# A change to a kernel

A Trainium2 kernel in Tile for eight cores. Each change is traced through the code before it is run; then its result is given, and at the end why.

## The inputs

From the reference program:

~~~python
D_MODEL = 1024
BATCH = 1
SEQ = 2048
DEPTH = 1
CTX_LEN = 256
GRID_W = 64
EXPAND = 2
MIX_WIDTH = EXPAND * D_MODEL
HGRN_WIDTH = MIX_WIDTH // 2
FOURIER_WIDTH = MIX_WIDTH - HGRN_WIDTH
HGRN_HEAD_DIM = 128
HGRN_HEADS = HGRN_WIDTH // HGRN_HEAD_DIM
FOURIER_GROUPS = 4
FOURIER_GROUP_DIM = FOURIER_WIDTH // FOURIER_GROUPS
IN_WIDTH = 5 * HGRN_WIDTH + 2 * FOURIER_WIDTH
CHUNK = 32
POS_BASE = 10000.0
EPS = 1e-6
F_MIN = 1e-6
kernel_name = "hybrid_hgrn2_fnet_prefix"
F32 = jnp.float32
_drawn_inputs = setup_float32
def setup_float32(seed: int = 0) -> dict:
    key = jax.random.key(0)
    ks = jax.random.split(key, 14)
    d = D_MODEL
    nrm = lambda k, s: jax.random.normal(k, s, dtype=F32)
    return {
        "x": nrm(ks[0], (BATCH, SEQ, d)),
        "c": nrm(ks[1], (BATCH, d)),
        "ctx": nrm(ks[2], (BATCH, CTX_LEN, d)),
        "c_ctx": nrm(ks[3], (d,)),
        "norm_w": 1.0 + 0.02 * nrm(ks[4], (DEPTH, d)),
        "w_ada": 0.5 * d ** -0.5 * nrm(ks[5], (DEPTH, d, 3 * d)),
        "b_ada": 0.01 * nrm(ks[6], (DEPTH, 3 * d)),
        "w_in": d ** -0.5 * nrm(ks[7], (DEPTH, d, IN_WIDTH)),
        "lower_bounds": 1.0 + 0.1 * nrm(ks[8], (2, DEPTH, HGRN_WIDTH)),
        "hgrn_norm_w": 1.0 + 0.02 * nrm(ks[9], (DEPTH, HGRN_WIDTH)),
        "w_fourier": FOURIER_GROUP_DIM ** -0.5 * nrm(ks[10], (DEPTH, FOURIER_GROUPS, FOURIER_GROUP_DIM, FOURIER_GROUP_DIM)),
        "b_fourier": 0.01 * nrm(ks[11], (DEPTH, FOURIER_WIDTH)),
        "w_out": MIX_WIDTH ** -0.5 * nrm(ks[12], (DEPTH, MIX_WIDTH, d)),
        "final_norm_w": 1.0 + 0.02 * nrm(ks[13], (d,)),
    }
def setup_float32(seed=0):
    import zlib
    import numpy as np
    out = dict(_drawn_inputs(seed))
    spreads = {}
    factors = {'ctx': 51.148,
     'c_ctx': 64.0,
     'norm_w': 8.0,
     'b_ada': 8.0,
     'hgrn_norm_w': 27.864,
     'b_fourier': 51.017,
     'final_norm_w': 7.815}
    for name, (base, spread) in spreads.items():
        noise = np.random.default_rng([zlib.crc32(name.encode()), seed]).standard_normal(out[name].shape)
        drawn = base * np.exp(spread * noise) if base else spread * noise
        out[name] = __import__('jax').numpy.asarray(drawn.astype(out[name].dtype))
    for name, factor in factors.items():
        out[name] = (out[name] * factor).astype(out[name].dtype)
    return out
def setup_inputs():
    return {k: jnp.asarray(v).astype(jnp.bfloat16) for k, v in setup_float32(0).items()}
~~~

## The kernel

This version passes the check below. Lines that stand in the diff are not repeated here, as marked.

~~~python
import numpy as np
# ... lines 2 to 7 stand in the diff
BF = mybir.dt.bfloat16
U8 = mybir.dt.uint8
AF = mybir.ActivationFunctionType
OP = mybir.AluOpType
ALL = ("core_a", "core_b", "hbm")
G8 = [list(range(8))]
L = 2048
D = 1024
EPS = 1e-6
F_MIN = 1e-6
LEVELS = (1, 2, 4, 8, 16)
def input_shard_spec():
    return {
        "x": (None, ALL, None),
        "ctx": (None, ALL, None),
        "w_ada": (None, None, ALL),
        "b_ada": (None, ALL),
        "hgrn_norm_w": (None, ALL),
        "b_fourier": (None, ALL),
        "w_fourier": (None, ("core_a", "core_b"), None, "hbm"),
    }
def _bf(a):
    return np.ascontiguousarray(a).astype(ml_dtypes.bfloat16)
def _pos_table():
    quarter = D // 4
    omega = np.power(10000.0, -np.arange(quarter) / quarter)
    t = np.arange(L)
    row, col = (t // 64)[:, None] * omega, (t % 64)[:, None] * omega
    return np.concatenate([np.sin(row), np.cos(row), np.sin(col), np.cos(col)], -1)
def _tables():
    out = {"pos": _bf(_pos_table())}
    a = np.arange(256)
    ang = 2 * np.pi * ((a[:, None] * a[None]) % 256) / 256
    cc = np.concatenate([np.cos(ang), np.sin(ang)], 1) / 16.0
    out["chan"] = _bf(cc.reshape(2, 128, 512).transpose(1, 0, 2))
    t = np.arange(1, 1025)
    k = np.arange(0, 1025)
    ang = 2 * np.pi * ((t[:, None] * k[None]) % L) / L
    half = np.where(t == 1024, 0.5, 1.0)[:, None]
    s = 1.0 / np.sqrt(L)
    c = np.cos(ang) * half * s
    sn = np.sin(ang) * half * s
    out["cosx"] = _bf(c[:, 1024].reshape(8, 128).T)
    out["cost"] = _bf(c[:, :1024].reshape(8, 128, 1024).transpose(1, 0, 2))
    out["sint"] = _bf(sn[:, :1024].reshape(8, 128, 1024).transpose(1, 0, 2))
    out["ident"] = _bf(np.eye(128))
    i = np.arange(128)
    ms = [(i[:, None] == i[None])]
    for h in LEVELS:
        bi, bj = i[:, None] // h, i[None] // h
        ms.append((bi // 2 == bj // 2) & (bi != bj))
    m = np.stack(ms, 0).astype(np.uint8)
    out["mask"] = np.ascontiguousarray(m.transpose(1, 0, 2))
    return out
def kernel(tc, ins, outs):
    nc = tc.nc
    out = outs[0]
    tab = {k: nc.inline_tensor(v, name="tb_" + k) for k, v in _tables().items()}
    pid = nc.sync.partition_id()
    import contextlib
    with contextlib.ExitStack() as es:
        P = es.enter_context(tc.sbuf_pool(name="p", bufs=1))
        W = es.enter_context(tc.sbuf_pool(name="w", bufs=2))
        PS = es.enter_context(tc.psum_pool(name="ps", bufs=1))
        placed = []
        def sb(shape, dt, name, a=0, b=9):
            size = int(np.prod(shape[1:])) * (4 if dt == F32 else 1 if dt == U8 else 2)
            size = -(-size // 32) * 32
            busy = sorted((o, o + z) for o, z, a_, b_ in placed if not (b_ < a or b < a_))
            off = 0
            for lo, hi in busy:
                if off + size <= lo:
                    break
                off = max(off, hi)
            placed.append((off, size, a, b))
            return P.tile(shape, dt, name=name, offset=off)
        def mm(shape=(128, 512), dt=F32, tag="mm", bufs=4):
            return PS.tile(list(shape), dt, name=tag, tag=tag, bufs=bufs)
        def vap(t, off, dims, p0=0, np_=128):
            a = t[:]
            pst = a.ap[0][0]
            return bass.AP(a.tensor, a.offset + p0 * pst + off, [[pst, np_]] + [list(d) for d in dims])
        ident = sb([128, 128], BF, "ident")
        nc.sync.dma_start(ident[:], tab["ident"][:])
        xs = sb([128, 2, D], BF, "xs", 0, 0)
        nc.sync.dma_start(xs[:], ins["x"][0].rearrange("(j p) d -> p j d", p=128))
        pos = sb([128, 2, D], BF, "pos", 0, 0)
        nc.sync.dma_start(pos[:], tab["pos"][bass.ds(pid * 256, 256), :].rearrange("(j p) d -> p j d", p=128))
        cx = sb([32, D], BF, "cx", 0, 0)
        nc.sync.dma_start(cx[:], ins["ctx"][0])
        rows = sb([29, 128], BF, "rows", 0, 0)
        nc.sync.dma_start(rows[0:8, :], ins["c"][:].flatten().rearrange("(k p) -> k p", p=128))
        nc.sync.dma_start(rows[8:16, :], ins["c_ctx"][:].rearrange("(k p) -> k p", p=128))
        nc.sync.dma_start(rows[16:24, :], ins["norm_w"][:].flatten().rearrange("(k p) -> k p", p=128))
        nc.sync.dma_start(rows[24:27, :], ins["b_ada"][:].flatten().rearrange("(k p) -> k p", p=128))
        nc.sync.dma_start(rows[27:28, :], ins["hgrn_norm_w"][:])
        nc.sync.dma_start(rows[28:29, :], ins["b_fourier"][:])
        wada = sb([128, 8, 384], BF, "wada", 0, 0)
        nc.sync.dma_start(wada[:], ins["w_ada"][0].rearrange("(k p) n -> p k n", p=128))
        wi = ins["w_in"][0].rearrange("(k p) n -> p k n", p=128)
        wu = sb([128, 8, 256], BF, "wu", 0, 1)
        uoff = (pid // 2) * 256 + 5 * 1024
        nc.sync.dma_start(wu[:], wi[:, :, bass.ds(uoff, 256)])
        wfo = sb([128, 2, 128], BF, "wfo", 0, 1)
        nc.sync.dma_start(wfo[:], ins["w_fourier"][0, 0].rearrange("(k p) n -> p k n", p=128))
        chan = sb([128, 2, 512], BF, "chan", 0, 1)
        nc.sync.dma_start(chan[:], tab["chan"][:])
        wcol = {}
        for nm, j in (("zf", 1), ("zb", 2), ("v", 0), ("q", 3), ("ga", 4), ("gf", 6)):
            wcol[nm] = sb([128, 8, 128], BF, "w_" + nm, 0, 2)
            nc.sync.dma_start(wcol[nm][:], wi[:, :, bass.ds(pid * 128 + j * 1024, 128)])
        mask = sb([128, 6, 128], U8, "mask", 0, 3)
        nc.sync.dma_start(mask[:], tab["mask"][:])
        mhalf = sb([128, 2], F32, "mhalf")
        nc.gpsimd.memset(mhalf[:], -0.5)
        def rstd_of(ss, n, np_, nm):
            t = sb([128, n], F32, nm + "_m")
            nc.vector.tensor_scalar(t[:np_], ss[:np_], 1.0 / D, EPS, OP.mult, OP.add)
            r = sb([128, n], F32, nm + "_r")
# ... lines 127 to 133 stand in the diff
            nc.scalar.activation(junk[:], xp[:, j], AF.Square, accum_out=ssx[:, j:j + 1])
        rx = rstd_of(ssx, 2, 128, "rx")
        ssc = sb([128, 1], F32, "ssc")
        nc.scalar.activation(junk[:32], cx[:], AF.Square, accum_out=ssc[:32])
        rc = rstd_of(ssc, 1, 32, "rc")
        hn = sb([128, 2, D], BF, "hn", 0, 0)
        for j in range(2):
            nc.vector.tensor_scalar(hn[:, j], xp[:, j], rx[:, j:j + 1], None, OP.mult)
        hc = sb([32, D], BF, "hc", 0, 0)
        nc.vector.tensor_scalar(hc[:], cx[:], rc[:32], None, OP.mult)
        hT = sb([128, 8, 256], BF, "hT", 0, 1)
        hcT = sb([128, 8, 32], BF, "hcT", 0, 1)
        for kk in range(4):
            t = mm((128, 2, 256), BF, "tr", 2)
            for a in range(2):
                for j in range(2):
                    nc.tensor.transpose(t[:, a, j * 128:(j + 1) * 128],
                                        hn[:, j, (2 * kk + a) * 128:(2 * kk + a + 1) * 128], ident[:])
            (nc.vector.tensor_copy if kk % 2 else nc.scalar.copy)(hT[:, 2 * kk:2 * kk + 2], t[:])
        t = mm((128, 8, 32), BF, "tr", 2)
        for k in range(8):
            nc.tensor.transpose(t[:, k], hc[:, k * 128:(k + 1) * 128], ident[:32, :32])
        nc.vector.tensor_copy(hcT[:], t[:])
        t = mm((128, 32), BF, "tr", 2)
        nc.tensor.transpose(t[:, 0:29].opt() if False else vap(t, 0, [[1, 29]]), rows[:], ident[:29, :29])
        cols = sb([128, 32], F32, "cols")
        nc.vector.tensor_copy(cols[:, 0:29], t[:, 0:29])
        sig = sb([128, 16], F32, "sig", 0, 0)
        nc.scalar.activation(sig[:], cols[:, 0:16], AF.Sigmoid)
        scb = sb([128, 2, 8], BF, "scb", 0, 0)
        nc.vector.tensor_tensor(scb[:].rearrange("p a b -> p (a b)"), sig[:], cols[:, 0:16], OP.mult)
        adaT = sb([128, 6], F32, "adaT")
        pa = mm()
        for j in range(3):
            for k in range(8):
                nc.tensor.matmul(pa[:, 2 * j:2 * j + 2], lhsT=wada[:, k, j * 128:(j + 1) * 128],
                                 rhs=scb[:, :, k], start=(k == 0), stop=(k == 7))
        for j in range(3):
            nc.vector.tensor_scalar(adaT[:, 2 * j:2 * j + 2], pa[:, 2 * j:2 * j + 2],
                                    cols[:, 24 + j:25 + j], None, OP.add)
        ada = sb([128, 24, 2], F32, "ada")
        hall = sb([128, 8, 2048], BF, "hall", 0, 1)
        hcall = sb([128, 8, 256], BF, "hcall", 0, 1)
        tile_mesh_allgather_device(tc, ada[:].rearrange("p (r j) c -> p r (j c)", r=8), adaT[:],
                                   "R p f -> S p R f", replica_groups=G8)
        tile_mesh_allgather_device(tc, hcall[:], hcT[:].rearrange("p k t -> p (k t)"),
                                   "R p f -> S p R f", replica_groups=G8)
        tile_mesh_allgather_device(tc, hall[:], hT[:].rearrange("p k t -> p (k t)"),
                                   "R p f -> S p R f", replica_groups=G8)
        smul = sb([128, 8, 2], F32, "smul")
        for c in range(2):
            nc.vector.scalar_tensor_tensor(smul[:, :, c], ada[:, 8:16, c], 1.0, cols[:, 16:24], OP.add, OP.mult)
        wuT = sb([128, 2, 1024], BF, "wuT", 1, 1)
        for c in range(2):
            for kk in range(2):
                t = mm((128, 512), BF, "tr", 2)
                for a in range(4):
                    nc.tensor.transpose(t[:, a * 128:(a + 1) * 128],
                                        wu[:, kk * 4 + a, c * 128:(c + 1) * 128], ident[:])
                (nc.vector.tensor_copy if kk % 2 else nc.scalar.copy)(
                    wuT[:, c, kk * 512:(kk + 1) * 512], t[:])
        mcs = sb([128, 2, 256], BF, "mcs", 1, 1)
        for m in range(2):
            t = mm()
            for cs in range(2):
                for k in range(2):
                    nc.tensor.matmul(t[:, cs * 128:(cs + 1) * 128],
                                     lhsT=chan[:, k, cs * 256 + m * 128: cs * 256 + (m + 1) * 128],
                                     rhs=wfo[:, k], start=(k == 0), stop=(k == 1))
            nc.vector.tensor_copy(mcs[:, m], t[:, 0:256])
        wab = sb([128, 8, 256], BF, "wab", 1, 3)
        wabn = sb([128, 8, 256], BF, "wabn", 1, 3)
        for kk in range(4):
            t = mm()
            for a in range(2):
                for m in range(2):
                    nc.tensor.matmul(t[:, a * 256:(a + 1) * 256],
                                     lhsT=wuT[:, m, (2 * kk + a) * 128:(2 * kk + a + 1) * 128],
                                     rhs=mcs[:, m], start=(m == 0), stop=(m == 1))
            nc.scalar.copy(wab[:, 2 * kk:2 * kk + 2].rearrange("p a b -> p (a b)"), t[:])
# ... lines 214 to 318 stand in the diff
                nc.tensor.matmul(t[:, 0:256], lhsT=hm[:, k, f0:f0 + 128], rhs=wab[:, k], start=(k == 0), stop=False)
# ... lines 320 to 377 stand in the diff
                    lv4 = lv[:].rearrange("p (c t) -> p c t", c=4)
# ... lines 379 to 403 stand in the diff
                    nc.scalar.copy(Sh[d_][:, c], S0[d_][:])
# ... lines 405 to 411 stand in the diff
        nc.gpsimd.memset(ones[:], 1.0 / 128)
        epsc = sb([128, 1], F32, "epsc")
# ... lines 414 to 428 stand in the diff
            nc.tensor.matmul(ms[:], lhsT=ones[:], rhs=o2[:], start=True, stop=True)
            lnv = W.tile([128, 512], F32, name="lnv")
            nc.scalar.activation(lnv[:], ms[:], AF.Ln, bias=epsc[:])
# ... lines 432 to 465 stand in the diff
        gbc = sb([128, D], F32, "gbc", 5, 6)
        for n in range(2):
            t = mm()
            for a in range(4):
                k = n * 4 + a
                dg = W.tile([128, 128], BF, name="dg")
# ... lines 472 to 498 stand in the diff
~~~

## The check

Each version is built for the chip and then run in the instruction-level simulator with its race detector on. The run must end, and the outputs must be finite and agree with the reference within bounds. A version can fail by a data race, a semaphore race, a deadlock, NaN or inf, wrong values, a read of memory that it has not written, or a refusal by the build. The simulator fills memory that was never written with NaN and refuses most reads of bytes that still belong to an earlier tile. Tile gives a tile its slot at its first write; tiles of one tag take their slots in the order in which the code first writes them, while other ready work may be reordered; a deadlock over slots is found when the kernel is built.

## Change 1, to the kernel above

~~~diff
--- before.py
+++ after.py
@@ -2,6 +2,8 @@
 import ml_dtypes
 import concourse.bass as bass
 from concourse import mybir
+from concourse.libnrt import PhysicalAddress
+from concourse import replica_groups as rgs
 from concourse.kernels.custom_comms.mesh import (
     tile_mesh_allgather_device, tile_mesh_alltoall_device)
 F32 = mybir.dt.float32
@@ -127,7 +129,7 @@
             nc.gpsimd.tensor_tensor(r[:np_], t[:np_], mhalf[:np_, 0:n], OP.pow)
             return r
         junk = sb([128, D], BF, "junk", 0, 9)
-        xp = sb([128, 2, D], F32, "xp", 0, 9)
+        xp = sb([128, 2, D], BF, "xp", 0, 9)
         nc.vector.tensor_tensor(xp[:], xs[:], pos[:], OP.add)
         ssx = sb([128, 2], F32, "ssx")
         for j in range(2):
@@ -214,105 +216,121 @@
         nc.vector.tensor_copy(wabn[:, :, 0:128], wab[:, :, 0:128])
         nc.vector.tensor_scalar(wabn[:, :, 128:256], wab[:, :, 128:256], -1.0, None, OP.mult)
         hm = sb([128, 8, L], BF, "hm", 1, 3)
-        hcm = sb([128, 8, 256], BF, "hcm", 1, 1)
         hall4 = hall[:].rearrange("p r (k t) -> p r k t", k=8)
         hcall4 = hcall[:].rearrange("p r (k t) -> p r k t", k=8)
         for k in range(8):
+            nc.vector.tensor_scalar(hm[:, k].rearrange("p (r t) -> p r t", r=8), hall4[:, :, k],
+                                    smul[:, k, 0:1], ada[:, k, 0:1], OP.mult, OP.add)
+        hcm = sb([128, 8, 256], BF, "hcm", 1, 3)
+        for k in range(8):
             nc.vector.tensor_scalar(hcm[:, k].rearrange("p (r t) -> p r t", r=8), hcall4[:, :, k],
                                     smul[:, k, 1:2], ada[:, k, 1:2], OP.mult, OP.add)
-        for k in range(8):
-            nc.vector.tensor_scalar(hm[:, k].rearrange("p (r t) -> p r t", r=8), hall4[:, :, k],
-                                    smul[:, k, 0:1], ada[:, k, 0:1], OP.mult, OP.add)
-        hr = sb([128, 8, 1024], BF, "hr", 1, 3)
-        for k in range(8):
-            nc.gpsimd.tensor_copy(hr[:, k], vap(hm, k * L + L - 1, [[-1, 1024]]))
         cost = sb([128, 8, 1024], BF, "cost", 2, 4)
         nc.sync.dma_start(cost[:], tab["cost"][:])
         sint = sb([128, 8, 1024], BF, "sint", 2, 4)
         nc.sync.dma_start(sint[:], tab["sint"][:])
         cosx = sb([128, 8], BF, "cosx", 0, 4)
         nc.sync.dma_start(cosx[:], tab["cosx"][:])
-        KT = sb([128, 2, L], BF, "KT", 2, 4)
-        QT = sb([128, 2, L], BF, "QT", 2, 4)
-        qr = sb([128, L], BF, "qr", 2, 3)
-        T1 = sb([128, 2, L], F32, "T1", 2, 3)
-        kc = sb([128, 2, 256], F32, "kc", 1, 1)
-        fc = sb([128, 2, 256], F32, "fc", 1, 1)
-        for d_, nm in enumerate(("zf", "zb")):
-            t = mm()
-            for k in range(8):
-                nc.tensor.matmul(t[:, 0:256], lhsT=wcol[nm][:, k], rhs=hcm[:, k], start=(k == 0), stop=(k == 7))
-            nc.scalar.activation(kc[:, d_], t[:, 0:256], AF.Sigmoid, scale=-1.0)
-            nc.scalar.activation(fc[:, d_], t[:, 0:256], AF.Sigmoid)
-        nc.vector.tensor_scalar(fc[:], fc[:], F_MIN, None, OP.max)
-        vc = sb([128, 2, 128], BF, "vc", 1, 1)
-        t = mm()
-        for s in range(2):
-            for k in range(8):
-                nc.tensor.matmul(t[:, s * 128:(s + 1) * 128], lhsT=hcm[:, k, s * 128:(s + 1) * 128],
-                                 rhs=wcol["v"][:, k], start=(k == 0), stop=(k == 7))
-        nc.scalar.copy(vc[:].rearrange("p a b -> p (a b)"), t[:, 0:256])
-        wsc = sb([128, 2, 256], F32, "wsc", 1, 1)
-        zero = sb([128, 256], F32, "zero", 1, 1)
-        nc.gpsimd.memset(zero[:], 0.0)
-        nc.vector.memset(wsc[:, 0, 255:256], 1.0)
-        nc.vector.memset(wsc[:, 1, 0:1], 1.0)
-        nc.vector.tensor_tensor_scan(vap(wsc, 254, [[-1, 255]]), vap(fc, 255, [[-1, 255]]), zero[:, 0:255],
-                                     1.0, OP.mult, OP.add)
-        nc.vector.tensor_tensor_scan(wsc[:, 1, 1:256], fc[:, 1, 0:255], zero[:, 0:255], 1.0, OP.mult, OP.add)
-        kwc = sb([128, 2, 256], BF, "kwc", 1, 1)
-        nc.vector.tensor_tensor(kwc[:], kc[:], wsc[:], OP.mult)
-        t = mm((128, 512), BF, "tr", 2)
-        for d_ in range(2):
-            for s in range(2):
-                nc.tensor.transpose(t[:, d_ * 256 + s * 128: d_ * 256 + (s + 1) * 128],
-                                    kwc[:, d_, s * 128:(s + 1) * 128], ident[:])
-        kwT = sb([128, 512], BF, "kwT", 1, 1)
-        nc.scalar.copy(kwT[:], t[:])
+        NT = 4
+        KT = [sb([128, 2, 512], BF, f"KT{i}", 2, 4) for i in range(NT)]
+        QT = [sb([128, 2, 512], BF, f"QT{i}", 2, 4) for i in range(NT)]
+        qr = [sb([128, 512], BF, f"qr{i}", 2, 3) for i in range(NT)]
+        PW = [sb([128, 4, 128], BF, f"PW{i}", 2, 4) for i in range(NT)]
+        v = [sb([128, 4, 128], BF, f"v{i}", 2, 4) for i in range(NT)]
+        KTT = [[sb([128, 4, 128], BF, f"KTT{d_}{i}", 2, 4) for i in range(NT)] for d_ in range(2)]
+        T128 = [sb([128, 2, 4], F32, f"T128_{i}", 2, 4) for i in range(NT)]
+        sga = [sb([128, 512], BF, f"sga{i}", 2, 4) for i in range(NT)]
+        sgf = [sb([128, 512], BF, f"sgf{i}", 2, 4) for i in range(NT)]
+        ab = [sb([128, 256], BF, f"ab{j}", 2, 4) for j in range(8)]
+        tots = {}
+        bcol = sb([128, 1], F32, "bcol")
         S0 = [sb([128, 128], F32, "Sf", 1, 4), sb([128, 128], F32, "Sb", 1, 4)]
         Sh = [sb([128, 16, 128], BF, "Shf", 4, 4), sb([128, 16, 128], BF, "Shb", 4, 4)]
-        t = mm()
-        for d_ in range(2):
-            for s in range(2):
-                nc.tensor.matmul(t[:, d_ * 128:(d_ + 1) * 128],
-                                 lhsT=kwT[:, d_ * 256 + s * 128: d_ * 256 + (s + 1) * 128],
-                                 rhs=vc[:, s], start=(s == 0), stop=(s == 1))
-        nc.vector.tensor_copy(S0[0][:], t[:, 0:128])
-        nc.vector.tensor_copy(S0[1][:], t[:, 128:256])
-        NT = 4
         def proj(nm, tt):
             t = mm()
             for k in range(8):
                 nc.tensor.matmul(t[:], lhsT=wcol[nm][:, k], rhs=hm[:, k, tt * 512:(tt + 1) * 512],
                                  start=(k == 0), stop=(k == 7))
             return t
-        for tt in range(NT):
-            sl = slice(tt * 512, (tt + 1) * 512)
-            for d_, nm in enumerate(("zf", "zb")):
-                t = proj(nm, tt)
-                nc.scalar.activation(KT[:, d_, sl], t[:], AF.Sigmoid, scale=-1.0)
-                nc.scalar.activation(T1[:, d_, sl], t[:], AF.Sigmoid)
-                nc.vector.tensor_scalar(T1[:, d_, sl], T1[:, d_, sl], F_MIN, None, OP.max)
-        for tt in range(NT):
-            sl = slice(tt * 512, (tt + 1) * 512)
-            nc.scalar.activation(qr[:, sl], proj("q", tt)[:], AF.Silu)
-        v = sb([128, 16, 128], BF, "v", 2, 4)
-        for tt in range(NT):
+        def do_z(tt, d_):
+            if d_ == 0:
+                tots[tt, 1] = W.tile([128, 2, 512], F32, name="T1", bufs=2)
+            T1 = tots[tt, 1]
+            t = proj(("zf", "zb")[d_], tt)
+            nc.scalar.activation(KT[tt][:, d_], t[:], AF.Sigmoid, scale=-1.0)
+            nc.scalar.activation(T1[:, d_], t[:], AF.Sigmoid)
+            nc.gpsimd.tensor_scalar(T1[:, d_], T1[:, d_], F_MIN, None, OP.max)
+            if d_ == 1:
+                for h in (1, 2, 4, 8, 16, 32, 64):
+                    nb = 512 // h
+                    if h == 64:
+                        tots[tt, 128] = T128[tt]
+                    else:
+                        tots[tt, 2 * h] = W.tile([128, 2, nb // 2], F32, name=f"T{2 * h}", bufs=2)
+                    src = tots[tt, h][:].rearrange("p d (i two) -> p d i two", two=2)
+                    nc.gpsimd.tensor_tensor(tots[tt, 2 * h][:], src[:, :, :, 0], src[:, :, :, 1], OP.mult)
+        def do_q(tt):
+            nc.scalar.activation(qr[tt][:], proj("q", tt)[:], AF.Silu)
+        def do_v(tt):
             t = mm()
             for a in range(4):
                 for k in range(8):
                     o0 = tt * 512 + a * 128
                     nc.tensor.matmul(t[:, a * 128:(a + 1) * 128], lhsT=hm[:, k, o0:o0 + 128],
                                      rhs=wcol["v"][:, k], start=(k == 0), stop=(k == 7))
-            nc.scalar.copy(v[:, tt * 4:(tt + 1) * 4].rearrange("p a b -> p (a b)"), t[:])
-        sga = sb([128, L], BF, "sga", 2, 4)
-        sgf = sb([128, L], BF, "sgf", 2, 4)
-        for tt in range(NT):
-            sl = slice(tt * 512, (tt + 1) * 512)
-            nc.scalar.activation(sga[:, sl], proj("ga", tt)[:], AF.Silu)
-            nc.scalar.activation(sgf[:, sl], proj("gf", tt)[:], AF.Silu)
-        ab = sb([128, 8, 256], BF, "ab", 3, 4)
-        for j in range(8):
+            nc.scalar.copy(v[tt][:].rearrange("p a b -> p (a b)"), t[:])
+        def do_g(nm, tt):
+            dst = (sga if nm == "ga" else sgf)[tt]
+            nc.scalar.activation(dst[:], proj(nm, tt)[:], AF.Silu)
+        kc = sb([128, 2, 256], F32, "kc", 1, 3)
+        fc = sb([128, 2, 256], F32, "fc", 1, 3)
+        vc = sb([128, 2, 128], BF, "vc", 1, 3)
+        wsc = sb([128, 2, 256], F32, "wsc", 1, 3)
+        zero = sb([128, 256], F32, "zero", 1, 3)
+        nc.gpsimd.memset(zero[:], 0.0)
+        nc.gpsimd.memset(wsc[:, 0, 255:256], 1.0)
+        nc.gpsimd.memset(wsc[:, 1, 0:1], 1.0)
+        kwc = sb([128, 2, 256], BF, "kwc", 1, 3)
+        kwT = sb([128, 512], BF, "kwT", 1, 3)
+        def ctx_z():
+            t = mm()
+            for d_, nm in enumerate(("zf", "zb")):
+                for k in range(8):
+                    nc.tensor.matmul(t[:, d_ * 256:(d_ + 1) * 256], lhsT=wcol[nm][:, k], rhs=hcm[:, k],
+                                     start=(k == 0), stop=(k == 7))
+            nc.scalar.activation(kc[:].rearrange("p a b -> p (a b)"), t[:], AF.Sigmoid, scale=-1.0)
+            nc.scalar.activation(fc[:].rearrange("p a b -> p (a b)"), t[:], AF.Sigmoid)
+            nc.gpsimd.tensor_scalar(fc[:], fc[:], F_MIN, None, OP.max)
+        def ctx_v():
+            t = mm()
+            for s in range(2):
+                for k in range(8):
+                    nc.tensor.matmul(t[:, s * 128:(s + 1) * 128], lhsT=hcm[:, k, s * 128:(s + 1) * 128],
+                                     rhs=wcol["v"][:, k], start=(k == 0), stop=(k == 7))
+            nc.scalar.copy(vc[:].rearrange("p a b -> p (a b)"), t[:, 0:256])
+            nc.vector.tensor_tensor_scan(vap(wsc, 254, [[-1, 255]]), vap(fc, 255, [[-1, 255]]), zero[:, 0:255],
+                                         1.0, OP.mult, OP.add)
+            nc.vector.tensor_tensor_scan(wsc[:, 1, 1:256], fc[:, 1, 0:255], zero[:, 0:255], 1.0, OP.mult, OP.add)
+            nc.gpsimd.tensor_tensor(kwc[:], kc[:], wsc[:], OP.mult)
+        def ctx_s():
+            t = mm((128, 512), BF, "tr", 2)
+            for d_ in range(2):
+                for s in range(2):
+                    nc.tensor.transpose(t[:, d_ * 256 + s * 128: d_ * 256 + (s + 1) * 128],
+                                        kwc[:, d_, s * 128:(s + 1) * 128], ident[:])
+            nc.scalar.copy(kwT[:], t[:])
+            t = mm()
+            for d_ in range(2):
+                for s in range(2):
+                    nc.tensor.matmul(t[:, d_ * 128:(d_ + 1) * 128],
+                                     lhsT=kwT[:, d_ * 256 + s * 128: d_ * 256 + (s + 1) * 128],
+                                     rhs=vc[:, s], start=(s == 0), stop=(s == 1))
+            nc.scalar.copy(S0[0][:], t[:, 0:128])
+            nc.scalar.copy(S0[1][:], t[:, 128:256])
+        hr = sb([128, 8, 1024], BF, "hr", 1, 3)
+        def do_hr(k):
+            nc.gpsimd.tensor_copy(hr[:, k], vap(hm, k * L + L - 1, [[-1, 1024]]))
+        def do_ab(j):
             t = mm()
             for k in range(8):
                 f0 = 128 * j + 1
@@ -320,58 +338,69 @@
             for k in range(8):
                 nc.tensor.matmul(t[:, 0:256], lhsT=hr[:, k, 128 * j:128 * j + 128], rhs=wabn[:, k],
                                  start=False, stop=(k == 7))
-            nc.scalar.copy(ab[:, j], t[:, 0:256])
-        t = mm()
-        for k in range(8):
-            nc.tensor.matmul(t[:, 0:1], lhsT=wab[:, k, 0:128], rhs=hm[:, k, 0:1], start=(k == 0), stop=(k == 7))
-        bcol = sb([128, 1], F32, "bcol")
-        nc.vector.tensor_scalar(bcol[:], t[:, 0:1], 1.0 / float(np.sqrt(L)), cols[:, 28:29], OP.mult, OP.add)
-        tots = {1: T1}
-        n = L
-        for h in (2, 4, 8, 16, 32, 64, 128):
-            n //= 2
-            tots[h] = sb([128, 2, n], F32, f"T{h}", 3, 4)
-        PW = sb([128, 16, 128], BF, "PW", 3, 4)
-        for tt in range(NT):
-            sl = slice(tt * 512, (tt + 1) * 512)
-            t0 = tt * 512
-            for h in (1, 2, 4, 8, 16, 32, 64):
-                nb = 512 // h
-                src = tots[h][:, :, tt * nb:(tt + 1) * nb].rearrange("p d (i two) -> p d i two", two=2)
-                nc.gpsimd.tensor_tensor(tots[2 * h][:, :, tt * nb // 2:(tt + 1) * nb // 2],
-                                        src[:, :, :, 0], src[:, :, :, 1], OP.mult)
-            nc.vector.tensor_tensor(QT[:, 0, sl], qr[:, sl], T1[:, 1, sl], OP.mult)
-            nc.vector.tensor_tensor(QT[:, 1, sl], qr[:, sl], T1[:, 0, sl], OP.mult)
-            PWt = PW[:, tt * 4:(tt + 1) * 4, :]
+            nc.scalar.copy(ab[j][:], t[:, 0:256])
+        def do_bcol():
+            t = mm()
+            for k in range(8):
+                nc.tensor.matmul(t[:, 0:1], lhsT=wab[:, k, 0:128], rhs=hm[:, k, 0:1], start=(k == 0), stop=(k == 7))
+            nc.vector.tensor_scalar(bcol[:], t[:, 0:1], 1.0 / float(np.sqrt(L)), cols[:, 28:29], OP.mult, OP.add)
+        yF = sb([128, 8, 256], BF, "yF", 2, 5)
+        yFf = yF[:].rearrange("p a b -> p (a b)")
+        pq = {}
+        def do_pe(tt):
+            pq[0] = pe = mm()
+            for j in range(8):
+                nc.tensor.matmul(pe[:], lhsT=ab[j][:, 0:128], rhs=cost[:, j, tt * 512:(tt + 1) * 512],
+                                 start=(j == 0), stop=(j == 7))
+        def do_qo(tt):
+            pe, qo = pq[0], mm()
+            for j in range(8):
+                nc.tensor.matmul(qo[:], lhsT=ab[j][:, 128:256], rhs=sint[:, j, tt * 512:(tt + 1) * 512],
+                                 start=(j == 0), stop=(j == 7))
+            qs = W.tile([128, 512], F32, name="t1")
+            nc.scalar.copy(qs[:], qo[:])
+            nc.vector.scalar_tensor_tensor(yFf[:, tt * 512:(tt + 1) * 512], pe[:], bcol[:], qs[:], OP.add, OP.subtract)
+            s0 = 1 if tt == 0 else 0
+            nn = 512 - s0
+            nc.vector.scalar_tensor_tensor(vap(yF, L - tt * 512 - s0, [[-1, nn]]), pe[:, s0:512], bcol[:],
+                                           qs[:, s0:512], OP.add, OP.add)
+        def do_ylast():
+            t = mm()
+            for j in range(8):
+                nc.tensor.matmul(t[:, 0:1], lhsT=ab[j][:, 0:128], rhs=cosx[:, j:j + 1], start=(j == 0), stop=(j == 7))
+            nc.vector.tensor_scalar(yFf[:, 1024:1025], t[:, 0:1], bcol[:], None, OP.add)
+            for tt in range(NT):
+                sl = slice(tt * 512, (tt + 1) * 512)
+                nc.vector.tensor_tensor(yFf[:, sl], yFf[:, sl], sgf[tt][:], OP.mult)
+        def scan_tile(tt):
+            K, Q, T1 = KT[tt], QT[tt], tots[tt, 1]
+            nc.vector.tensor_tensor(Q[:, 0], qr[tt][:], T1[:, 1], OP.mult)
+            nc.vector.tensor_tensor(Q[:, 1], qr[tt][:], T1[:, 0], OP.mult)
             def put(li, ps):
-                nc.vector.copy_predicated(PWt, mask[:, li:li + 1].to_broadcast([128, 4, 128]),
+                nc.vector.copy_predicated(PW[tt][:], mask[:, li:li + 1].to_broadcast([128, 4, 128]),
                                           ps[:].rearrange("p (c t) -> p c t", c=4))
             lv = mm(tag="lv", bufs=2)
             for c in range(4):
-                o0 = t0 + c * 128
+                cs = slice(c * 128, (c + 1) * 128)
                 for d_ in range(2):
-                    nc.tensor.matmul(lv[:, c * 128:(c + 1) * 128], lhsT=KT[:, d_, o0:o0 + 128],
-                                     rhs=qr[:, o0:o0 + 128], start=(d_ == 0), stop=(d_ == 1))
+                    nc.tensor.matmul(lv[:, cs], lhsT=K[:, d_, cs], rhs=qr[tt][:, cs], start=(d_ == 0), stop=(d_ == 1))
             put(0, lv)
-            def update(h):
-                nb = 512 // (2 * h)
-                n = L // h
-                act_k = vap(KT, t0, [[2 * h, nb], [L + h, 2], [1, h]])
-                act_q = vap(QT, t0, [[2 * h, nb], [L + h, 2], [1, h]])
-                b0 = t0 // h
-                tk = vap(tots[h], b0 + 1, [[2, nb], [n - 1, 2], [0, h]])
-                tq = vap(tots[h], n + b0 + 1, [[2, nb], [-n - 1, 2], [0, h]])
-                nc.vector.tensor_tensor(act_k, act_k, tk, OP.mult)
-                nc.vector.tensor_tensor(act_q, act_q, tq, OP.mult)
             for li, h in enumerate((1, 2, 4, 8, 16, 32, 64)):
+                yield
                 lv = mm(tag="lv", bufs=2)
                 for c in range(4):
-                    o0 = t0 + c * 128
+                    o0 = c * 128
                     dims = [[2 * h, 64 // h], [1, h]]
-                    nc.tensor.matmul(vap(lv, c * 128 + h, dims), lhsT=KT[:, 0, o0:o0 + 128],
-                                     rhs=vap(QT, L + o0 + h, dims), start=True, stop=True)
-                    nc.tensor.matmul(vap(lv, c * 128, dims), lhsT=KT[:, 1, o0:o0 + 128],
-                                     rhs=vap(QT, o0, dims), start=True, stop=True)
+                    nc.tensor.matmul(vap(lv, o0 + h, dims), lhsT=K[:, 0, o0:o0 + 128],
+                                     rhs=vap(Q, 512 + o0 + h, dims), start=True, stop=True)
+                    nc.tensor.matmul(vap(lv, o0, dims), lhsT=K[:, 1, o0:o0 + 128],
+                                     rhs=vap(Q, o0, dims), start=True, stop=True)
+                nb, n = 512 // (2 * h), 512 // h
+                Th = tots[tt, h]
+                act_k = vap(K, 0, [[2 * h, nb], [512 + h, 2], [1, h]])
+                act_q = vap(Q, 0, [[2 * h, nb], [512 + h, 2], [1, h]])
+                nc.vector.tensor_tensor(act_k, act_k, vap(Th, 1, [[2, nb], [n - 1, 2], [0, h]]), OP.mult)
+                nc.vector.tensor_tensor(act_q, act_q, vap(Th, n + 1, [[2, nb], [-n - 1, 2], [0, h]]), OP.mult)
                 if h <= 16:
                     put(li + 1, lv)
                 else:
@@ -379,25 +408,54 @@
                     for i in range(128 // h):
                         pr = slice(h * i, h * i + h)
                         js = slice(h * (i ^ 1), h * (i ^ 1) + h)
-                        nc.scalar.copy(PWt[pr, :, js], lv4[pr, :, js])
-                update(h)
+                        nc.scalar.copy(PW[tt][pr, :, js], lv4[pr, :, js])
+            yield
+            for d_ in range(2):
+                t = mm((128, 512), BF, "tr", 2)
+                for a in range(4):
+                    nc.tensor.transpose(t[:, a * 128:(a + 1) * 128], K[:, d_, a * 128:(a + 1) * 128], ident[:])
+                nc.scalar.copy(KTT[d_][tt][:].rearrange("p a b -> p (a b)"), t[:])
+        def weave(tiles, items):
+            gens = [scan_tile(t) for t in tiles]
+            n = 9 * len(tiles)
+            done, at = 0, 0
+            for i in range(n):
+                next(gens[i % len(gens)], None)
+                want = (i + 1) * sum(c for c, _ in items) / n
+                while at < len(items) and done + items[at][0] / 2 <= want:
+                    done += items[at][0]
+                    items[at][1]()
+                    at += 1
+            for c, f in items[at:]:
+                f()
+        def I(cost_, f, *a):
+            return (cost_, lambda: f(*a))
+        for tt in (0, 3):
+            for d_ in range(2):
+                do_z(tt, d_)
+        do_q(0)
+        do_q(3)
+        weave((0, 3), [I(21, do_z, 1, 0), I(21, do_z, 1, 1), I(21, do_z, 2, 0), I(21, do_z, 2, 1), I(21, ctx_z),
+                       I(21, do_q, 1), I(21, do_q, 2), I(10, ctx_v)]
+              + [I(0, do_hr, k) for k in range(8)]
+              + [I(21, do_v, t) for t in (0, 3)] + [I(8, ctx_s)])
+        weave((1, 2), [I(21, do_v, t) for t in (1, 2)] + [I(1, do_bcol)]
+              + [I(22, do_ab, j) for j in range(8)]
+              + [I(21, do_g, "gf", t) for t in range(4)]
+              + [I(21, do_pe, 0), I(21, do_qo, 0), I(21, do_pe, 1), I(21, do_qo, 1), I(1, do_ylast)]
+              + [I(21, do_g, "ga", t) for t in range(4)])
         wo = sb([128, 16, D], BF, "wo", 4, 9)
         nc.sync.dma_start(wo[:], ins["w_out"][0].rearrange("(k p) n -> p k n", p=128))
         fw = sb([128, D], BF, "fw", 4, 9)
         nc.sync.dma_start(fw[:], ins["final_norm_w"][:].partition_broadcast(128))
-        KTT = [sb([128, 16, 128], BF, "KTf", 4, 4), sb([128, 16, 128], BF, "KTb", 4, 4)]
+        yFa = sb([128, 8, 256], BF, "yFa", 4, 6)
+        tile_mesh_alltoall_device(tc, yFa[:], yF[:], replica_groups=G8)
         for step in range(NT):
             for d_ in range(2):
                 tt = step if d_ == 0 else NT - 1 - step
-                t = mm((128, 512), BF, "tr", 2)
-                for a in range(4):
-                    o0 = tt * 512 + a * 128
-                    nc.tensor.transpose(t[:, a * 128:(a + 1) * 128], KT[:, d_, o0:o0 + 128], ident[:])
-                nc.scalar.copy(KTT[d_][:, tt * 4:(tt + 1) * 4].rearrange("p a b -> p (a b)"), t[:])
                 dS = mm()
                 for a in range(4):
-                    c = tt * 4 + a
-                    nc.tensor.matmul(dS[:, a * 128:(a + 1) * 128], lhsT=KTT[d_][:, c], rhs=v[:, c],
+                    nc.tensor.matmul(dS[:, a * 128:(a + 1) * 128], lhsT=KTT[d_][tt][:, a], rhs=v[tt][:, a],
                                      start=True, stop=True)
                 for a in (range(4) if d_ == 0 else range(3, -1, -1)):
                     c = tt * 4 + a
@@ -405,7 +463,7 @@
                     if (d_, c) in ((0, 15), (1, 0)):
                         continue
                     nxt = W.tile([128, 128], F32, name=f"St{d_}", bufs=2)
-                    nc.vector.scalar_tensor_tensor(nxt[:], S0[d_][:], tots[128][:, d_, c:c + 1],
+                    nc.vector.scalar_tensor_tensor(nxt[:], S0[d_][:], T128[tt][:, d_, a:a + 1],
                                                    dS[:, a * 128:(a + 1) * 128], OP.mult, OP.add)
                     S0[d_] = nxt
         ones = sb([128, 128], BF, "ones")
@@ -414,15 +472,12 @@
         nc.gpsimd.memset(epsc[:], EPS)
         yA = sb([128, 8, 256], BF, "yA", 4, 5)
         for tt in range(NT):
-            sl = slice(tt * 512, (tt + 1) * 512)
             t = mm()
             for a in range(4):
-                c = tt * 4 + a
                 ts_ = slice(a * 128, (a + 1) * 128)
-                o0 = c * 128
-                nc.tensor.matmul(t[:, ts_], lhsT=v[:, c], rhs=PW[:, c], start=True, stop=False)
-                nc.tensor.matmul(t[:, ts_], lhsT=Sh[0][:, c], rhs=QT[:, 1, o0:o0 + 128], start=False, stop=False)
-                nc.tensor.matmul(t[:, ts_], lhsT=Sh[1][:, c], rhs=QT[:, 0, o0:o0 + 128], start=False, stop=True)
+                nc.tensor.matmul(t[:, ts_], lhsT=v[tt][:, a], rhs=PW[tt][:, a], start=True, stop=False)
+                nc.tensor.matmul(t[:, ts_], lhsT=Sh[0][:, tt * 4 + a], rhs=QT[tt][:, 1, ts_], start=False, stop=False)
+                nc.tensor.matmul(t[:, ts_], lhsT=Sh[1][:, tt * 4 + a], rhs=QT[tt][:, 0, ts_], start=False, stop=True)
             o2 = W.tile([128, 512], BF, name="o2")
             nc.scalar.activation(o2[:], t[:], AF.Square)
             ms = mm()
@@ -432,34 +487,9 @@
             rs = lnv
             nc.scalar.activation(rs[:], lnv[:], AF.Exp, scale=-0.5)
             t1 = W.tile([128, 512], F32, name="t1")
-            nc.vector.scalar_tensor_tensor(t1[:], t[:], cols[:, 27:28], sga[:, sl], OP.mult, OP.mult)
+            nc.vector.scalar_tensor_tensor(t1[:], t[:], cols[:, 27:28], sga[tt][:], OP.mult, OP.mult)
             nc.vector.tensor_tensor(yA[:, 2 * tt:2 * tt + 2].rearrange("p a b -> p (a b)"), t1[:], rs[:], OP.mult)
-        yF = sb([128, 8, 256], BF, "yF", 4, 5)
-        yFf = yF[:].rearrange("p a b -> p (a b)")
-        ysp = sb([128, L], BF, "ysp", 4, 4)
-        for tt in range(2):
-            pe, qo = mm(), mm()
-            for j in range(8):
-                nc.tensor.matmul(pe[:], lhsT=ab[:, j, 0:128], rhs=cost[:, j, tt * 512:(tt + 1) * 512],
-                                 start=(j == 0), stop=(j == 7))
-            for j in range(8):
-                nc.tensor.matmul(qo[:], lhsT=ab[:, j, 128:256], rhs=sint[:, j, tt * 512:(tt + 1) * 512],
-                                 start=(j == 0), stop=(j == 7))
-            qs = W.tile([128, 512], F32, name="t1")
-            nc.scalar.copy(qs[:], qo[:])
-            nc.vector.scalar_tensor_tensor(ysp[:, tt * 512:(tt + 1) * 512], pe[:], bcol[:], qs[:], OP.add, OP.subtract)
-            s0 = 1 if tt == 0 else 0
-            nn = 512 - s0
-            nc.vector.scalar_tensor_tensor(vap(ysp, L - tt * 512 - s0, [[-1, nn]]), pe[:, s0:512], bcol[:],
-                                           qs[:, s0:512], OP.add, OP.add)
-        t = mm()
-        for j in range(8):
-            nc.tensor.matmul(t[:, 0:1], lhsT=ab[:, j, 0:128], rhs=cosx[:, j:j + 1], start=(j == 0), stop=(j == 7))
-        nc.vector.tensor_scalar(ysp[:, 1024:1025], t[:, 0:1], bcol[:], None, OP.add)
-        nc.vector.tensor_tensor(yFf, ysp[:], sgf[:], OP.mult)
-        yFa = sb([128, 8, 256], BF, "yFa", 5, 6)
         yAa = sb([128, 8, 256], BF, "yAa", 5, 6)
-        tile_mesh_alltoall_device(tc, yFa[:], yF[:], replica_groups=G8)
         tile_mesh_alltoall_device(tc, yAa[:], yA[:], replica_groups=G8)
         onef = sb([128, 128], BF, "onef", 5, 6)
         nc.gpsimd.memset(onef[:], 1.0)
@@ -472,27 +502,47 @@
                 nc.vector.tensor_scalar(dg[:], ident[:], ada[:, 16 + k, 0:1], None, OP.mult)
                 nc.tensor.matmul(t[:, a * 128:(a + 1) * 128], lhsT=onef[:], rhs=dg[:], start=True, stop=True)
             nc.scalar.copy(gbc[:, n * 512:(n + 1) * 512], t[:])
-        fin = sb([128, 2, D], BF, "fin", 6, 9)
+        fin = [sb([128, D], BF, f"fin{j}", 6, 9) for j in range(2)]
+        fall = [sb([128, 7, D], BF, f"fall{j}", 5, 9) for j in range(2)]
+        opt = {}
         for j in range(2):
-            res = sb([128, D], F32, f"res{j}", 6, 9)
             for n in range(2):
-                ns = slice(n * 512, (n + 1) * 512)
-                t = mm()
-                for i, (y, b0) in enumerate(((yFa, 8), (yAa, 0))):
+                opt[j, n] = t = mm()
+                for r in range(8):
+                    nc.tensor.matmul(t[:], lhsT=yFa[:, r, j * 128:(j + 1) * 128],
+                                     rhs=wo[:, 8 + r, n * 512:(n + 1) * 512], start=(r == 0), stop=False)
+        with tc.collective(replica_groups=G8, shared_outs=[f[:] for f in fall], sems=2) as cc:
+            for j in range(2):
+                res = sb([128, D], F32, f"res{j}", 6, 9)
+                for n in range(2):
+                    ns = slice(n * 512, (n + 1) * 512)
+                    t = opt[j, n]
                     for r in range(8):
-                        nc.tensor.matmul(t[:], lhsT=y[:, r, j * 128:(j + 1) * 128], rhs=wo[:, b0 + r, ns],
-                                         start=(i == 0 and r == 0), stop=(i == 1 and r == 7))
-                nc.vector.tensor_tensor(res[:, ns], t[:], gbc[:, ns], OP.mult)
-                nc.vector.tensor_tensor(res[:, ns], res[:, ns], xp[:, j, ns], OP.add)
-            ss = W.tile([128, 1], F32, name="ss")
-            nc.scalar.activation(junk[:], res[:], AF.Square, accum_out=ss[:])
-            tm = W.tile([128, 1], F32, name="tm")
-            nc.vector.tensor_scalar(tm[:], ss[:], 1.0 / D, EPS, OP.mult, OP.add)
-            rr = W.tile([128, 1], F32, name="rr")
-            nc.gpsimd.tensor_tensor(rr[:], tm[:], mhalf[:, 0:1], OP.pow)
-            nc.vector.scalar_tensor_tensor(fin[:, j], res[:], rr[:], fw[:], OP.mult, OP.mult)
-        fall = sb([128, 8, 2 * D], BF, "fall", 7, 9)
-        tile_mesh_allgather_device(tc, fall[:], fin[:].rearrange("p j d -> p (j d)"), "R p f -> S p R f",
-                                   replica_groups=G8)
-        fr = fall[:].rearrange("p r (j d) -> p (r j) d", j=2)
-        nc.sync.dma_start(out[0].rearrange("(m p) d -> p m d", p=128), fr)
+                        nc.tensor.matmul(t[:], lhsT=yAa[:, r, j * 128:(j + 1) * 128], rhs=wo[:, r, ns],
+                                         start=False, stop=(r == 7))
+                    nc.vector.tensor_tensor(res[:, ns], t[:], gbc[:, ns], OP.mult)
+                    nc.vector.tensor_tensor(res[:, ns], res[:, ns], xp[:, j, ns], OP.add)
+                ss = W.tile([128, 1], F32, name="ss")
+                nc.scalar.activation(junk[:], res[:], AF.Square, accum_out=ss[:])
+                tm = W.tile([128, 1], F32, name="tm")
+                nc.vector.tensor_scalar(tm[:], ss[:], 1.0 / D, EPS, OP.mult, OP.add)
+                rr = W.tile([128, 1], F32, name="rr")
+                nc.gpsimd.tensor_tensor(rr[:], tm[:], mhalf[:, 0:1], OP.pow)
+                nc.vector.scalar_tensor_tensor(fin[j][:], res[:], rr[:], fw[:], OP.mult, OP.mult)
+                orow = out[0].rearrange("(r j p) d -> j p r d", j=2, p=128)[j]
+                for arm in tc.SwitchCoreId([mybir.EngineType.Pool, mybir.EngineType.SP], n=128):
+                    me = arm.logical % 8
+                    phys = [rgs.logical_to_physical_core_id(arm.logical - me + r, arm.pa.node_id) for r in range(8)]
+                    if me:
+                        dst = PhysicalAddress.from_phys(phys[0], arm.pa.node_id)
+                        cc.remote_dma(fall[j][:, me - 1], fin[j][:], remote_sem=cc.sems[j], pid=dst.pnc,
+                                      routing_id=dst.rid,
+                                      dma_engine_mask=rgs.get_dma_mask_from_physical(phys[me], phys[0]))
+                    else:
+                        if j == 0:
+                            cc.wait_entry_barrier(synchronizes=[f[:] for f in fall])
+                        n_in = sum(bin(rgs.get_dma_mask_from_physical(phys[r], phys[0])).count("1")
+                                   for r in range(1, 8))
+                        cc.wait_inc(cc.sems[j], n_in, acquire=[fall[j][:]])
+                        nc.sync.dma_start(orow[:, 0], fin[j][:])
+                        nc.sync.dma_start(orow[:, 1:8], fall[j][:])
~~~

### Trace

1. Hunks in order.
- Imports: `PhysicalAddress`, `rgs`.
- `xp`: F32 to BF, 8192 to 4096 bytes.
- `hm` is built before `hcm`; `hcm` lives 1..3; `hr` moves into `do_hr`.
- `KT`, `QT`, `qr`, `PW`, `v`, `KTT`, `sga`, `sgf`, `ab` are split into per-tile buffers. T1..T64 become W tiles with `bufs=2`; `T128` is a P tile.
- Projections, context path, Fourier path and scan become functions and a generator, interleaved by `weave`, using PSUM tags mm (4), tr (2), lv (2).
- `yF` and its all-to-all move ahead of the state loop; `ysp` goes.
- The state and output loops are re-indexed.
- Final product: the yF half accumulates early into `opt`. The last allgather becomes a hand-written collective with `sems=2` that gathers to core 0.

2. Space. First-fit by hand from `sb`:
- Phase-0 and permanent tiles reach 91104 (`smul`). `hm` is 91104-123872, `cosx` ends at 123904.
- `cost`/`sint` take 54176-86944, the bytes of `hall`. `KT0`,`KT1` take 256-4352; `KT2`..`QT1` 13568-21760; `QT2`,`QT3` 47072-51168. `qr` and `T128` fill leftovers, `PW` takes 86944-91040.
- `v` ends at 128000, `KTT` 136192, `sga`/`sgf` 144384, `ab2..7` 147456, `bcol` 147488, `S0` 148512, context tiles 158240, `hr` 174624, `yF` 178720, `ones` and `epsc` 179008.
- W: T1..T64 give 8192+4096+2048+1024+512+256+128 = 16256; t1 4096, St0/St1 2048, o2 2048, lnv 4096, dg 512, ss/tm/rr 192. Total 29248.
- Sum 208256. The Trainium skill's SBUF page gives 224 KiB minus 16 KiB scratch, about 208 KiB. It fits with about 4,600 bytes to spare, unless the collective helpers take SBUF of their own, which is not printed.
- `wo` gets exactly 91104-123872, the dead `hm`. `Shf`/`Shb` get 4352-12544 over `qr0`, `wab` and `wabn`. `fall` fits in the dead `cost`/`sint` range.

3. Placement lifetimes. `wcol` is tagged 0..2 but read by `do_g("ga", t)` late in the second weave. Does a later tile overwrite it? Tiles over 23552-35840 are `fw`, `yFa`, `yA`, first written after the weaves in code order. Their writes wait for the release of `wcol`, and no `wcol` reader depends on them. `cost` over `hall` waits only for the `hm` loop; `PW` over `hcall` only for the `hcm` loop. No cycle.

4. W slots. First weave: total cost 207 over 18 trips, 11.5 each. Trip 0 runs the first part of tile 0, then 10.5 <= 11.5 emits `do_z(1, 0)`. That allocates the third T1, while T1 of tile 0 is still to be read by the h=1 update on trip 2. Is this a slot deadlock? The write of T1(1) waits for T1(0). The h=1 update needs `K`, `Q`, T1(0) and the level-1 matmuls, whose lv slot is freed by `put(0, lv)`. None needs T1(1).

5. A tighter case: `ctx_v` is emitted on trip 13 (152 <= 161), before the h=64 updates on trips 14 and 15. Its vector scan reads `fc` after the GpSimd max in `ctx_z`. In code order GpSimd has the trees of tiles 1 and 2 first, whose T64 writes need T64(0) and T64(3), released by those h=64 updates. In strict code order on every engine this would close a cycle: Vector scan, GpSimd max, T64(2), h=64 update. But the links from tree to max and from scan to update are queue positions only; no data or tag joins them. Slots go out at first write and other ready work may pass, so the updates, ready from tiles 0 and 3, go ahead. No true cycle remains, though the schedule leans on that reordering.

6. PSUM tags. A blocked `do_z` holds mm slots, but the scan uses lv only, and tr only at its end. The tr order is KTT of 0, KTT of 3, then `ctx_s` (trip 17, 203 <= 207), then KTT of 1 and 2. `ctx_s` needs nothing of scans 1 and 2. `do_qo` needs `pe` and `qo` together, two of four. `opt` holds four mm slots and no mm tile follows. 4+2+2 = 8 banks.

7. Scan indices. `K` is [2, 512], so direction 1 is at 512. For h=1, nb=256, n=512: `act_k` alternates even positions of direction 0 with 512+1+2i. `vap(Th, 1, [[2, nb], [n - 1, 2], [0, h]])` reads 1+2i, then 512+2i. For h=64, nb=4, n=8: odd totals, then 8+2i. Last `K` element: 3*128+576+63 = 1023. `act_q` mirrors it. Level matmuls precede the update in the code, so they keep the old `K` and `Q`. `PW` is covered: diagonal, five masked levels, then 32- and 64-row block copies at starts 0, 32, 64, 96. Closed.

8. Accumulation. `ctx_z` puts two groups into one bank: the second `start` follows the first group's `stop`. The PSUM page says `first_mm` clears bits and not data, so columns 0:256 survive. `do_ab` and `opt` each open one group per bank; `opt` closes with `stop=(r == 7)` on the `yAa` pass.

9. New GpSimd operands (`T1` max, `fc`, `kc`, `kwc`, `wsc`) are in SBUF; none is in PSUM. Each core handles its own partitions. The split `S0` copies are ACT reads of PSUM, legal.

10. Fourier writes. `do_hr` runs in weave one, `do_ab` in weave two; `bcol` precedes `do_pe`. `yF`: direct 0..1023; reversed from 2047 down 511 to 1537, then 1536 down to 1025; 1024 in `do_ylast`. All four `sgf` tiles are issued before `do_ylast`. The all-to-all follows. No unwritten element.

11. State loop. `T128[tt][:, d_, a:a + 1]` is the former column tt*4+a. `KTT`, `v`, `PW`, `QT[tt][:, d, ts_]` and `Sh[tt * 4 + a]` match by the same split. All `KTT` are written when each generator ends: eight yields, nine calls per tile, n = 18.

12. `xp` in bf16 rounds the residual once by about 2^-9 relative; sums of squares and the final norm average it. No amplification is seen.

13. Final collective. Core me sends `fin[j]` to `fall[j][:, me - 1]` on core 0; slots 0..6 are disjoint. `orow[:, 1:8]` reads them in order, and row r*256+j*128+p matches the input layout `(j p)`. Each half has its own semaphore, so j=1 arrivals cannot satisfy the wait for j=0. `n_in` sums popcounts of the same masks the senders pass, with sender and receiver in the same order. The waiting arm names `acquire=[fall[j][:]]` before its DMA.

14. Do senders wait until core 0's `fall` is free? Only `me == 0` calls `wait_entry_barrier`, and only for j=0. Whether `remote_dma` itself waits is in the builder, not printed; `shared_outs` names both `fall` tiles, and a core that sends nothing is the one needing an explicit wait. No fault can be shown.

15. Only core 0 writes `out`; formerly all eight did. Which copy the check reads is not printed. If every core's copy is compared, seven are unwritten.

16. Weighing. No data, index, bank or space fault is certain. The riskiest new access is the T64 write in the woven trees (step 5), closed by h=64 updates that need nothing from it; next comes the gather to core 0, closed by `cc.wait_inc(cc.sems[j], n_in, acquire=[fall[j][:]])`. Doubt remains over steps 14 and 15 and the narrow space margin. A pass is the likelier result.

Verdict before the run: it passes the check (chance of passing: 71 in 100).

### Result

The version passed the check.

## Why change 1 passed

A near version read memory that it had not written, or went out of bounds:

~~~text
concourse.bass_interp.WorkerFailure: Worker process crashed during simulation: 2 (exit code 1), 4 (exit code 1), 5 (exit code 1), 6 (exit code 1), 8 (exit code 1)
Worker 2 raised RuntimeError: Attempt to read data for sbuf tensor fall0_1828 (id: 205) accessed memory that's potentially conflicting with
- cost_347 (line 85, id: 49)
(The other workers' errors are in this exception's `raised`, and on stderr.)
~~~

From that version to this one:

~~~diff
--- before.py
+++ after.py
@@ -401,5 +401,5 @@
                 act_q = vap(Q, 0, [[2 * h, nb], [512 + h, 2], [1, h]])
                 nc.vector.tensor_tensor(act_k, act_k, vap(Th, 1, [[2, nb], [n - 1, 2], [0, h]]), OP.mult)
-                nc.vector.tensor_tensor(act_q, act_q, vap(Th, n, [[2, nb], [-n + 1, 2], [0, h]]), OP.mult)
+                nc.vector.tensor_tensor(act_q, act_q, vap(Th, n + 1, [[2, nb], [-n - 1, 2], [0, h]]), OP.mult)
                 if h <= 16:
                     put(li + 1, lv)
@@ -530,5 +530,6 @@
                 nc.gpsimd.tensor_tensor(rr[:], tm[:], mhalf[:, 0:1], OP.pow)
                 nc.vector.scalar_tensor_tensor(fin[j][:], res[:], rr[:], fw[:], OP.mult, OP.mult)
-                for arm in tc.SwitchCoreId([mybir.EngineType.Pool], n=128):
+                orow = out[0].rearrange("(r j p) d -> j p r d", j=2, p=128)[j]
+                for arm in tc.SwitchCoreId([mybir.EngineType.Pool, mybir.EngineType.SP], n=128):
                     me = arm.logical % 8
                     phys = [rgs.logical_to_physical_core_id(arm.logical - me + r, arm.pa.node_id) for r in range(8)]
@@ -544,5 +545,4 @@
                                    for r in range(1, 8))
                         cc.wait_inc(cc.sems[j], n_in, acquire=[fall[j][:]])
-                orow = out[0].rearrange("(r j p) d -> j p r d", j=2, p=128)[j]
-                nc.sync.dma_start(orow[:, 0], fin[j][:])
-                nc.sync.dma_start(orow[:, 1:8], fall[j][:])
+                        nc.sync.dma_start(orow[:, 0], fin[j][:])
+                        nc.sync.dma_start(orow[:, 1:8], fall[j][:])
~~~

The risky place is who reads `fall`. It takes bytes of the dead `cost`, and only core 0's copy is ever filled, by `cc.remote_dma(fall[j][:, me - 1], ...)` sent from cores 1 to 7 to `phys[0]`. No core writes its own `fall` locally.

In the near version `nc.sync.dma_start(orow[:, 1:8], fall[j][:])` stood after the switch, so every core ran it. On a core with `me` above 0 nothing had arrived. The read after the switch still depends on the count that core 0's arm announces for `fall[j]`, but the join pads the other arms up to that count, so there the wait passes with no data behind it. Worker 2 reports this: reading `fall0_1828` met bytes still belonging to `cost_347`. That the other listed workers failed likewise is likely; their errors are not printed.

This version puts both output DMAs in the `else` arm and adds `mybir.EngineType.SP` to the switch, because the DMAs issue from `nc.sync`. Only core 0 reads `fall`. `cc.wait_inc(cc.sems[j], n_in, acquire=[fall[j][:]])` holds no engine; it makes that arm's later read of `fall[j]` wait for the `n_in` increments, with one semaphore per half.

The first hunk is a separate repair. The near version's `vap(Th, n, [[2, nb], [-n + 1, 2], [0, h]])` multiplied each query block by the total of its own block instead of its partner's. That stays in bounds and reads written totals, so it gives wrong values and has no part in this message.

The rule, from the check's statement and the message: for most reads, a core may read a tile only once its bytes have been written there as that tile's.

The trace in hindsight. Step 13 decided it: slots 0..6, a semaphore per half, and `acquire` before the DMA in the waiting arm. It never asked whether cores 1 to 7 read `fall`, the near version's fault; step 15 only notes "Only core 0 writes `out`". Step 16 ranked the T64 slots first. Step 5's cycle under strict code order recounts correctly (`ctx_v` on trip 13, updates on 14 and 15); the pass shows the build found an order. The pass also settles the space margin of step 2 and, for the check, step 15. Step 14 rested on unprinted builder code; no race was reported, and on a chip it is not run.

To carry over. When an allgather becomes a gather to one core, check that every read of the gathered tile stands in that core's arm, after the wait that acquires it; the other cores' copies are never written.
